# A change to a kernel

A Trainium2 kernel in raw Bass. Each change is traced through the code before it is run; then its result is given, and at the end why.

## The inputs

From the reference program:

~~~python
D_MODEL = 1024
BATCH = 1
SEQ = 1024
DEPTH = 1
CHUNK = 64
LEFT_CHUNKS = 8
BAND = LEFT_CHUNKS + 1
N_MEM = 256
D_MIX = D_MODEL
ATT_HEADS = 8
ATT_HEAD_DIM = 64
D_ATT = ATT_HEADS * ATT_HEAD_DIM
CONV_GROUPS = 8
CONV_GROUP_DIM = 64
D_CONV = CONV_GROUPS * CONV_GROUP_DIM
CONV_W = 3
MAX_REL = 256
N_REL = 2 * MAX_REL + 1
D_IN_PROJ = 3 * D_ATT + 3 * D_CONV
X_HEADS = 4
X_HEAD_DIM = 128
D_X = X_HEADS * X_HEAD_DIM
N_EXPERTS = 32
TOP_K = 4
D_FF = D_MODEL
SWIGLU_LIMIT = 7.0
SWIGLU_ALPHA = 1.702
EXPERT_BLOCK = 128
EPS = 1e-6
NEG_INF = -1e30
kernel_name = "hybrid_chunk_attn_shortconv_memxattn_moe"
_drawn_inputs = setup_inputs
def setup_inputs(seed: int = 0) -> dict:
    key = jax.random.key(seed)
    ks = jax.random.split(key, 26)
    f32 = jnp.float32
    def nrm(k, shape, scale):
        return jax.random.normal(k, shape, f32) * scale
    def gain(k, shape):
        return 1.0 + 0.1 * jax.random.normal(k, shape, f32)
    L = DEPTH
    return {
        "x": nrm(ks[0], (BATCH, SEQ, D_MODEL), 1.0),
        "mem": nrm(ks[1], (BATCH, N_MEM, D_MODEL), 1.0),
        "norm_mix_g": gain(ks[2], (L, D_MODEL)),
        "w_in": nrm(ks[3], (L, D_MODEL, D_IN_PROJ), D_MODEL ** -0.5),
        "q_norm_g": gain(ks[4], (L, ATT_HEAD_DIM)),
        "k_norm_g": gain(ks[5], (L, ATT_HEAD_DIM)),
        "rel_bias": nrm(ks[6], (L, ATT_HEADS, N_REL), 0.5),
        "conv_w": nrm(ks[7], (L, CONV_W, D_CONV), 0.5),
        "out_norm_a_g": gain(ks[8], (L, D_ATT)),
        "out_norm_b_g": gain(ks[9], (L, D_CONV)),
        "w_out": nrm(ks[10], (L, D_MIX, D_MODEL), D_MIX ** -0.5),
        "norm_xattn_g": gain(ks[11], (L, D_MODEL)),
        "norm_mem_g": gain(ks[12], (L, D_MODEL)),
        "w_xq": nrm(ks[13], (L, D_MODEL, D_X), D_MODEL ** -0.5),
        "w_xkv": nrm(ks[14], (L, D_MODEL, 2 * D_X), D_MODEL ** -0.5),
        "xq_norm_g": gain(ks[15], (L, X_HEAD_DIM)),
        "xk_norm_g": gain(ks[16], (L, X_HEAD_DIM)),
        "w_xo": nrm(ks[17], (L, D_X, D_MODEL), D_X ** -0.5),
        "norm_ffn_g": gain(ks[18], (L, D_MODEL)),
        "w_router": nrm(ks[19], (L, D_MODEL, N_EXPERTS), D_MODEL ** -0.5),
        "b_router": nrm(ks[20], (L, N_EXPERTS), 0.01),
        "w_gate_up": nrm(ks[21], (L, N_EXPERTS, D_MODEL, 2 * D_FF), D_MODEL ** -0.5),
        "b_gate_up": nrm(ks[22], (L, N_EXPERTS, 2 * D_FF), 0.02),
        "w_down": nrm(ks[23], (L, N_EXPERTS, D_FF, D_MODEL), D_FF ** -0.5),
        "b_down": nrm(ks[24], (L, N_EXPERTS, D_MODEL), 0.02),
    }
def setup_inputs(seed=0):
    import zlib
    import numpy as np
    out = dict(_drawn_inputs(seed))
    spreads = {}
    factors = {'b_gate_up': 6.836, 'b_down': 7.877}
    for name, (base, spread) in spreads.items():
        noise = np.random.default_rng([zlib.crc32(name.encode()), seed]).standard_normal(out[name].shape)
        drawn = base * np.exp(spread * noise) if base else spread * noise
        out[name] = __import__('jax').numpy.asarray(drawn.astype(out[name].dtype))
    for name, factor in factors.items():
        out[name] = (out[name] * factor).astype(out[name].dtype)
    return out
~~~

## The kernel

This version passes the check below. Parts that the changes do not touch are left out, as marked.

~~~python
from contextlib import ExitStack
import numpy as np
import concourse.bass as bass
import concourse.mybir as mybir
from concourse.alu_op_type import AluOpType as ALU
ACT = mybir.ActivationFunctionType
F32 = mybir.dt.float32
I32 = mybir.dt.int32
U32 = mybir.dt.uint32
AX_X = mybir.AxisListType.X
P = 128
D = 1024
KD = D // P
SEQ = 1024
# ... lines 15 to 20 left out
CS = CONV // P
# ... lines 22 to 29 left out
XH, XD = 4, 128
D_X = XH * XD
E = 32
TOPK = 4
FF = 1024
FS = FF // P
# ... lines 36 to 38 left out
UNIT = 256
UB = UNIT // P
# ... lines 41 to 44 left out
        self.nc, self.at = nc, base
# ... lines 46 to 58 left out
    m.ident = s.put("ident", [P, P])
    m.ones = s.put("ones", [P, P])
    m.before = s.put("before", [P, P])
    m.g_mix = s.put("g_mix", [P, KD])
    m.g_x = s.put("g_x", [P, KD])
    m.g_ffn = s.put("g_ffn", [P, KD])
# ... lines 65 to 80 left out
    m.ybT = s.put("ybT", [P, CS, SEQ])
# ... lines 82 to 102 left out
def phase_a(nc, m, d, sem, psum):
    trp = psum("a_tr", [P, 2, 512])
# ... lines 105 to 108 left out
    consts = sem("a_consts")
# ... lines 110 to 118 left out
    x_sq, x_ms, x_h, x_tr = sem("x_sq"), sem("x_ms"), sem("x_h"), sem("x_tr")
# ... lines 120 to 130 left out
    def rows(ap, t):
        return ap[bass.ds(t * P, P), :]
    with nc.Block() as block:
        @block.sync
        def _(sp):
# ... lines 136 to 152 left out
            for b in range(2):
                sp.dma_start(m.xin[b][:], rows(d.x, b)).then_inc(x_in[b], 16)
            with sp.Fori(0, TILES // 2 - 1) as i:
                for b in range(2):
                    seen = sp.snap(2 * i + (b + 1))
                    sp.wait_ge(x_tr, seen)
                    sp.dma_start(m.xin[b][:], rows(d.x, 2 * i + (b + 2))).then_inc(x_in[b], 16)
            m.n_gains = 16 * n_gains
        @block.gpsimd
        def _(pool):
            nc.gpsimd.memset(m.ident[:], 0.0).then_inc(consts, 1)
            nc.gpsimd.memset(m.ones[:], 1.0).then_inc(consts, 1)
            pool.wait_ge(consts, 2)
            nc.gpsimd.affine_select(out=m.ident[:], in_=m.ident[:], compare_op=ALU.not_equal, fill=1.0, base=0,
                                    pattern=[[-1, P]], channel_multiplier=1).then_inc(consts, 1)
            nc.gpsimd.affine_select(out=m.before[:], in_=m.ones[:], compare_op=ALU.is_gt, fill=0.0, base=0,
                                    pattern=[[1, P]], channel_multiplier=-1).then_inc(consts, 1)
# ... lines 170 to 188 left out
        def _(pe):
            pe.wait_ge(consts, 4)
# ... lines 191 to 217 left out
            def transpose_x(b, t1):
# ... lines 219 to 222 left out
                last.then_inc(x_tr, 1)
# ... lines 224 to 266 left out
            with pe.Fori(0, TILES // 2 - 1) as i:
                count = [pe.snap(2 * i + j) for j in (1, 2, 3)]
# ... lines 269 to 273 left out
        def _(act):
            act.sem_inc(kT_a, 1)
            act.wait_ge(gains, m.n_gains)
            def norm(b, landed, t1, sq, ms, h):
# ... lines 278 to 282 left out
                nc.scalar.activation(m.xin[b][:], m.xin[b][:], ACT.Copy, scale=m.ss[:, b, :]).then_inc(h, 1)
            def copy_out(b, gain, tr, t1, done):
                act.wait_ge(tr, t1)
                for k in range(KD // 2, KD):
                    last = nc.scalar.activation(m.hT[b][:, k, :], trp[:, 1, (k % 4) * P:(k % 4 + 1) * P], ACT.Copy,
                                                scale=gain[:, k:k + 1])
# ... lines 289 to 292 left out
            for b in range(MT):
# ... lines 294 to 299 left out
                nc.scalar.activation(m.kxT[:, :, b * P:(b + 1) * P], trp[:, 0, :].rearrange("p (h t) -> p h t", h=XH),
                                     ACT.Copy, scale=m.g_xk[:]).then_inc(m_kT, 1)
# ... lines 302 to 309 left out
            def tile(b, t, t1, t2, dma1, more):
# ... lines 311 to 331 left out
                nc.scalar.activation(m.kT[:, :, bass.ds(t * P, P)], trp[:, 1, :].rearrange("p (h t) -> p h t", h=PAIRS),
                                     ACT.Copy, scale=m.g_k[:]).then_inc(kT_a, 1)
            norm(0, (x_in[0], 16), 1, x_sq, x_ms, x_h)
            copy_out(0, m.g_mix, x_tr, 1, hT_a)
            with act.Fori(0, TILES // 2 - 1) as i:
                count = [act.snap(2 * i + j) for j in (1, 2, 3)]
# ... lines 338 to 343 left out
        def _(dve):
            nc.vector.memset(m.u[:, :, 0:CONV_W - 1], 0.0).then_inc(qT_v, 1)
            for c in (2, 3):
                dve.sem_inc(cv_free[c], 1)
# ... lines 348 to 366 left out
            for b in range(MT):
# ... lines 368 to 372 left out
                nc.vector.tensor_tensor(m.qn[:, 0:D_X].rearrange("p (h e) -> p h e", h=XH),
                                        qkp[:, 0, :].rearrange("p (h e) -> p h e", h=XH),
                                        m.ssqk[:, 0:XH].unsqueeze(2).to_broadcast([P, XH, XD]),
                                        ALU.mult).then_inc(m_kn, 1)
            def conv(c, t1):
# ... lines 378 to 383 left out
                nc.vector.scalar_tensor_tensor(m.ct[:], u[:, 1:P + 1], m.conv_w[:, 1, c:c + 1], m.ct[:], ALU.mult, ALU.add)
                dve.drain()
                nc.vector.scalar_tensor_tensor(m.ct[:], u[:, 0:P], m.conv_w[:, 0, c:c + 1], m.ct[:], ALU.mult, ALU.add)
                dve.drain()
                nc.vector.tensor_tensor(m.ybr[:, c, :], cvv[:, c % 2, 0, :], m.ct[:], ALU.mult).then_inc(cv_y[c], 1)
                nc.vector.tensor_copy(u[:, 0:2], u[:, P:P + 2]).then_inc(cv_free[c], 1)
                dve.drain()
            def tile(b, t, t1, t2, more):
# ... lines 392 to 395 left out
                if more:
                    copy_out(1 - b, m.g_mix, x_tr, t2, hT_v)
# ... lines 398 to 404 left out
                nc.vector.tensor_scalar(m.rb[:], sbp[:, 0:P], 1.0 / CONV, EPS, ALU.mult, ALU.add)
# ... lines 406 to 408 left out
                nc.vector.tensor_tensor(m.qn[:].rearrange("p (h e) -> p h e", h=16),
                                        qkp[:].rearrange("p a (h e) -> p (a h) e", e=HEAD),
                                        m.ssqk[:].unsqueeze(2).to_broadcast([P, 16, HEAD]), ALU.mult).then_inc(qn_v, 1)
                dve.wait_ge(brs_a, t1)
                for c in range(CS):
                    nc.vector.scalar_tensor_tensor(m.ybT[:, c, bass.ds(t * P, P)], m.ybr[:, c, :], m.g_b[:, c:c + 1],
                                                   m.rb[:], ALU.mult, ALU.mult)
                dve.wait_ge(qk_tr, t1)
                nc.vector.tensor_scalar(m.qT[:, :, bass.ds(t * P, P)], trp[:, 0, :].rearrange("p (h t) -> p h t", h=PAIRS),
                                        m.g_q[:], None, ALU.mult).then_inc(qT_v, 1)
            norm(0, 1, x_sq, x_ms)
            copy_out(0, m.g_mix, x_tr, 1, hT_v)
            with dve.Fori(0, TILES // 2 - 1) as i:
                count = [dve.snap(2 * i + j) for j in (1, 2, 3)]
                for b in range(2):
# ... lines 424 to 436 stand in the diff
STEADY = BAND_TILES
def spans(start, n):
    out, at = [], start
    while at < start + n:
        to = min(start + n, (at // 512 + 1) * 512)
        out.append((at, to))
        at = to
    return out
class Tile:
    def __init__(self, t, l, n, bands):
        self.t, self.m, self.l, self.n, self.bands = t, t, l, n, bands
        self.first = isinstance(t, int) and t == 0
def phase_b(nc, m, d, sem, psum):
# ... lines 450 to 458 left out
    sqq = yaT[:].rearrange("p k t -> p (k t)")
    qxn = oxT[:].rearrange("p h t -> p (h t)")
    assert s.at <= m.wide + 4 * KD * N_IN
    s.at = m.own
    qz = s.put("qz", [P, HEADS, P])
    ybs = s.put("ybs", [P, CS, P])
# ... lines 465 to 474 left out
    half = s.put("half", [P, XH])
    small = s.put("small", [P, 32])
    nm, rs = small[:, 0:8], small[:, 8:16]
    ssa, ssx, ssr = small[:, 16:17], small[:, 17:18], small[:, 18:19]
    ssq, nmx, rsx = small[:, 20:24], small[:, 24:28], small[:, 28:32]
    pw = s.put("pw", [P, 8])
    lg = qxn[:, TOPK * E:(TOPK + 1) * E]
    top = s.put("top", [P, 8])
    topi = s.put("topi", [P, 8], U32)
    topf = s.put("topf", [P, TOPK])
    eids = s.put("eids", [P, E])
    oneh = s.put("oneh", [P, TOPK, E])
    ohp = qxn[:, 0:TOPK * E].rearrange("p (k e) -> p k e", k=TOPK)
    mask = s.put("mask", [P, E])
    gsum = s.put("gsum", [P, 8])
    slotf = s.put("slotf", [P, TOPK])
    tok = s.put("tok", [P, TOPK])
    sloti = s.put("sloti", [P, TOPK], I32)
    pay = s.put("pay", [P, TOPK, 2], I32)
    assert s.at <= nc.sbuf_usable_end, s.at
    att = psum("b_att", [P, 2048])
    ps, ptp, po = att[:, 0:WINDOW], att[:, 1024:1024 + WINDOW], att[:, 1024 + WINDOW:1024 + WINDOW + P]
# ... lines 497 to 499 left out
    bias_in, consts, b_small = sem("b_bias"), sem("b_consts"), sem("b_small")
    zeroed, pads = sem("b_zeroed"), sem("b_pads")
    met_v, met_p = sem("b_met_v"), sem("b_met_p")
# ... lines 503 to 505 left out
    yb_p, x_in, x2_in = sem("yb_p"), sem("bx_in"), sem("x2_in")
    sqa_a, msa_v, pwa_p, ya_v, ta_mm, yaT_v = (sem(x) for x in ("sqa_a", "msa_v", "pwa_p", "ya_v", "ta_mm", "yaT_v"))
    pr_mm, x2_v = ([sem(f"{n}{i}") for i in range(2)] for n in ("pr_mm", "x2_v"))
    sq2_a, th_mm, hT_v, hT_a = (sem(x) for x in ("sq2_a", "th_mm", "bhT_v", "bhT_a"))
    xq_mm, sqq_a, msq_v, pwq_p, qxn_v, tq_mm, qxT_a = (
        sem(x) for x in ("xq_mm", "sqq_a", "msq_v", "pwq_p", "qxn_v", "tq_mm", "qxT_a"))
    sx_mm, mxx_v, exx_a, px_v, tx_mm, pxT_v, pxT_a, vx_mm, oxT_a = (
        sem(x) for x in ("sx_mm", "mxx_v", "exx_a", "px_v", "tx_mm", "pxT_v", "pxT_a", "vx_mm", "oxT_a"))
    xo_mm, x3_v = ([sem(f"{n}{i}") for i in range(2)] for n in ("xo_mm", "x3_v"))
    sq3_a, ms3_v, pw3_p, h3_a, tr_mm, rT_v, rT_a = (
        sem(x) for x in ("sq3_a", "ms3_v", "pw3_p", "h3_a", "tr_mm", "rT_v", "rT_a"))
    rt_mm, lg_v, top_v, eg_a, mask_v, rk_mm, slot_v, scat = (
        sem(x) for x in ("rt_mm", "lg_v", "top_v", "eg_a", "mask_v", "rk_mm", "slot_v", "scat"))
    x3_out, h3_out = sem("x3_out"), sem("h3_out")
    def after(eng, what, tile, times=1):
        if not tile.first:
            eng.wait_ge(what, tile.m * times)
    def run(eng, steps):
        def cycle(tiles):
            for name, i, lag in ORDER:
                if name in steps and tiles[lag]:
                    steps[name](i, tiles[lag])
        def at(c):
            return [Tile(t, t - 1 if t > 1 else None, t + 1, min(t + 1, BAND_TILES)) if 0 <= t < TILES else None
                    for t in range(c, c - LAGS - 1, -1)]
        for c in range(STEADY):
            cycle(at(c))
        with eng.Fori(STEADY, TILES) as c:
            v = [eng.snap(c + 1 - k) for k in range(LAGS + 3)]
            cycle([Tile(v[k + 1], v[k + 2], v[k], BAND_TILES) for k in range(LAGS + 1)])
        for c in range(TILES, TILES + LAGS):
            cycle(at(c))
    def rows(tile):
        return bass.ds(tile.t * P, P)
    with nc.Block() as block:
        @block.sync
        def _(sp):
# ... lines 543 to 550 left out
            def load_x(i, tile):
                if not tile.first:
# ... lines 553 to 555 left out
                sp.dma_start(xa[:], d.x[rows(tile), :]).then_inc(x_in, 16)
            def carry(i, tile):
                sp.wait_ge(x2_v[1], tile.n)
                if tile.first:
                    sp.wait_ge(pads, 16 * 2 * (PAD // P))
                else:
                    after(sp, x3_out, tile, 16)
                    after(sp, tr_mm, tile)
                    after(sp, h3_a, tile)
                sp.dma_start(xb[:], xa[:]).then_inc(x2_in, 16)
            def project_x(i, tile):
                if i == 1:
                    sp.wait_ge(x3_v[1], tile.n)
                    sp.dma_start(d.out[rows(tile), :], xb[:]).then_inc(x3_out, 16)
            def turn_r(i, tile):
                sp.wait_ge(h3_a, tile.n)
                sp.dma_start(d.h[rows(tile), :], sq).then_inc(h3_out, 16)
            run(sp, {"project_b": lambda i, tile: load_x(i, tile) if i == 0 else None, "project_x": project_x,
                     "turn_r": turn_r, "query": lambda i, tile: carry(i, tile) if i == 1 else None})
# ... lines 575 to 577 left out
        def _(pool):
            nc.gpsimd.memset(qz[:], 0.0).then_inc(zeroed, 1)
            nc.gpsimd.memset(half[:], -0.5).then_inc(consts, 1)
            nc.gpsimd.memset(m.seen[:], 0.0).then_inc(consts, 1)
            nc.gpsimd.iota(eids[:], [[1, E]], base=0, channel_multiplier=0, allow_small_or_imprecise_dtypes=True).then_inc(consts, 1)
            nc.gpsimd.iota(tok[:], [[0, TOPK]], base=0, channel_multiplier=1, allow_small_or_imprecise_dtypes=True).then_inc(consts, 1)
            pool.dma_start(w_r[:], d.w_router.rearrange("(k p) n -> p k n", p=P)).then_inc(b_small, 16)
            pool.dma_start(b_r[:], d.b_router.rearrange("(a n) -> a n", a=1).to_broadcast([P, E])).then_inc(b_small, 16)
            nc.gpsimd.memset(xb[:], 0.0).then_inc(zeroed, 1)
            pool.wait_ge(zeroed, 2)
            for b in range(PAD // P):
# ... lines 589 to 600 stand in the diff
            def norm_q(i, tile):
                pool.wait_ge(msq_v, tile.n)
                nc.gpsimd.tensor_tensor(pw[:, 4:8], ssq, half[:], ALU.pow).then_inc(pwq_p, 1)
            def turn_r(i, tile):
                pool.wait_ge(ms3_v, tile.n)
                nc.gpsimd.tensor_tensor(pw[:, 2:3], ssr, half[:, 0:1], ALU.pow).then_inc(pw3_p, 1)
            def rank(i, tile):
                pool.wait_ge(slot_v, tile.n)
                pool.sem_inc(met_p, 1)
# ... lines 610 to 616 stand in the diff
        def _(pe):
            def scores(h, tile):
                if h % 4 == 0:
                    pe.wait_ge(qz_v[h // 4], tile.n)
                if h:
                    pe.wait_ge(sc_v[h - 1], tile.n)
                else:
                    after(pe, sc_v[HEADS - 1], tile)
                for a, b in spans(0, tile.bands * P):
                    key = (tile.t - (tile.bands - 1)) * P + a
                    last = nc.tensor.matmul(ps[:, a:b], qz[:, h, :], m.kT[:, h // 2, bass.ds(key, b - a)],
                                            start=True, stop=True)
                last.then_inc(sc_mm[h], 1)
            def turn_p(h, tile):
# ... lines 631 to 633 left out
                else:
                    after(pe, o_v[HEADS - 1], tile)
                for j in range(tile.bands):
                    last = nc.tensor.transpose(ptp[:, j * P:(j + 1) * P], p[h % 2][:, j * P:(j + 1) * P], m.ident[:])
                last.then_inc(at_mm[h], 1)
            def values(h, tile):
                pe.wait_ge(pt_a[h], tile.n)
                for j in range(tile.bands):
                    last = nc.tensor.matmul(po, pt[:, j * P:(j + 1) * P],
                                            m.v[:, tile.t - (tile.bands - 1) + j, (h // 2) * P:(h // 2 + 1) * P],
                                            start=(j == 0), stop=(j == tile.bands - 1))
                last.then_inc(av_mm[h], 1)
            def turn_a(i, tile):
                pe.wait_ge(ya_v, tile.n)
                for k in range(CS):
                    last = nc.tensor.transpose(ptp[:, k * P:(k + 1) * P], o[:, k * P:(k + 1) * P], m.ident[:])
                last.then_inc(ta_mm, 1)
            def project_b(c, tile):
                pe.wait_ge(yb_p, tile.n)
                pe.wait_ge(w_in[0], 16)
                if c:
                    after(pe, qxT_a, tile)
                for k in range(CS):
                    nc.tensor.matmul(X[:, c * 512:(c + 1) * 512], ybs[:, k, :], w_out[:, CS + k, c * 512:(c + 1) * 512],
                                     start=(k == 0), stop=False)
            def project_a(c, tile):
# ... lines 660 to 663 left out
                last.then_inc(pr_mm[c], 1)
            def turn_h(i, tile):
# ... lines 666 to 677 left out
            def turn_q(i, tile):
# ... lines 679 to 682 left out
            def scores_x(i, tile):
# ... lines 684 to 689 left out
            def turn_x(i, tile):
                pe.wait_ge(px_v, tile.n)
                for j in range(XH * MT):
                    last = nc.tensor.transpose(Y[:, j * P:(j + 1) * P],
                                               px[:, j // MT, (j % MT) * P:(j % MT + 1) * P], m.ident[:])
                last.then_inc(tx_mm, 1)
# ... lines 696 to 703 left out
            def project_x(c, tile):
# ... lines 705 to 710 left out
            def turn_r(i, tile):
# ... lines 712 to 723 left out
            def rank(i, tile):
# ... lines 725 to 727 left out
            pe.wait_ge(consts, 4)
# ... lines 729 to 733 left out
        def _(act):
            def scores(h, tile):
# ... lines 736 to 738 left out
            def turn_p(h, tile):
# ... lines 740 to 745 left out
            def norm_a(i, tile):
# ... lines 747 to 750 left out
            def turn_h(i, tile):
# ... lines 752 to 756 left out
            def query(i, tile):
                if i:
                    act.wait_ge(xq_mm, tile.n)
                    nc.scalar.activation(sqq, X[:, 0:D_X], ACT.Square).then_inc(sqq_a, 1)
            def turn_q(i, tile):
                act.wait_ge(tq_mm, tile.n)
                nc.scalar.activation(qxT[:], X[:, 512:1024].rearrange("p (h t) -> p h t", h=XH), ACT.Copy,
                                     scale=m.g_xq[:]).then_inc(qxT_a, 1)
            def scores_x(i, tile):
# ... lines 766 to 770 left out
            def turn_x(i, tile):
                act.wait_ge(tx_mm, tile.n)
                nc.scalar.copy(pxT[:, 4:8, :], Y[:, 512:1024].rearrange("p (j t) -> p j t", j=4)).then_inc(pxT_a, 1)
# ... lines 774 to 776 left out
            def turn_r(i, tile):
# ... lines 778 to 784 left out
                nc.scalar.activation(sq, xb[:], ACT.Copy, scale=pw[:, 2:3]).then_inc(h3_a, 1)
# ... lines 786 to 793 left out
        def _(dve):
            def mean(ap, n):
                return nc.vector.tensor_scalar(ap, ap, 1.0 / n, EPS, ALU.mult, ALU.add)
            def stage(i, tile):
# ... lines 798 to 804 left out
            def scores(h, tile):
# ... lines 806 to 810 left out
                dve.sem_inc(met_v, 1)
# ... lines 812 to 815 left out
                nc.vector.tensor_scalar(nm[:, h:h + 1], nm[:, h:h + 1], -1.0, None, ALU.mult).then_inc(sc_v[h], 1)
            def values(h, tile):
                dve.wait_ge(ex_a[h], tile.n)
                nc.vector.reciprocal(rs[:, h:h + 1], rs[:, h:h + 1])
                dve.drain()
                dve.wait_ge(av_mm[h], tile.n)
                if h == 0:
                    after(dve, ta_mm, tile)
                nc.vector.tensor_scalar(o[:, h * HEAD:(h + 1) * HEAD], po[:, (h % 2) * HEAD:(h % 2 + 1) * HEAD],
                                        rs[:, h:h + 1], None, ALU.mult).then_inc(o_v[h], 1)
            def norm_a(i, tile):
                dve.wait_ge(sqa_a, tile.n)
                mean(ssa, D_ATT).then_inc(msa_v, 1)
            def scale_a(i, tile):
                dve.wait_ge(pwa_p, tile.n)
                nc.vector.tensor_scalar(o[:], o[:], pw[:, 0:1], None, ALU.mult).then_inc(ya_v, 1)
            def turn_a(i, tile):
# ... lines 833 to 836 left out
            def project_a(c, tile):
                dve.wait_ge(pr_mm[c], tile.n)
                dve.wait_ge(x_in, tile.n * 16)
                at = slice(c * 512, (c + 1) * 512)
                nc.vector.tensor_tensor(xa[:, at], X[:, at], xa[:, at], ALU.add).then_inc(x2_v[c], 1)
            def turn_h(i, tile):
# ... lines 843 to 846 left out
            def norm_q(i, tile):
# ... lines 848 to 854 left out
                nc.vector.tensor_scalar(ssq, ssq, 1.0 / XD, ssx, ALU.mult, ALU.add).then_inc(msq_v, 1)
                dve.wait_ge(pwq_p, tile.n)
                nc.vector.tensor_tensor(qxn.rearrange("p (h e) -> p h e", h=XH),
                                        X[:, 0:D_X].rearrange("p (h e) -> p h e", h=XH),
                                        pw[:, 4:8].unsqueeze(2).to_broadcast([P, XH, XD]), ALU.mult).then_inc(qxn_v, 1)
            def scores_x(i, tile):
# ... lines 861 to 863 left out
                nc.vector.tensor_scalar(nmx, nmx, -1.0, None, ALU.mult).then_inc(mxx_v, 1)
            def weigh_x(i, tile):
# ... lines 866 to 871 left out
            def turn_x(i, tile):
                dve.wait_ge(tx_mm, tile.n)
                nc.vector.tensor_copy(pxT[:, 0:4, :], Y[:, 0:512].rearrange("p (j t) -> p j t", j=4)).then_inc(pxT_v, 1)
            def project_x(c, tile):
# ... lines 876 to 878 left out
                nc.vector.tensor_tensor(xb[:, at], Y[:, at], xb[:, at], ALU.add).then_inc(x3_v[c], 1)
            def turn_r(i, tile):
# ... lines 881 to 886 left out
            def route(i, tile):
# ... lines 888 to 893 left out
                nc.vector.tensor_scalar(gsum[:, 0:1], top[:, 0:1], -1.0, None, ALU.mult).then_inc(top_v, 1)
                nc.vector.max_index(topi[:], top[:], lg)
                dve.drain()
                nc.vector.tensor_copy(topf[:], topi[:, 0:TOPK])
                dve.drain()
                nc.vector.tensor_tensor(oneh[:], eids[:].unsqueeze(1).to_broadcast([P, TOPK, E]),
                                        topf[:].unsqueeze(2).to_broadcast([P, TOPK, E]), ALU.is_equal)
                dve.drain()
                nc.vector.reduce_sum(mask[:], oneh[:].rearrange("p k e -> p e k"), AX_X).then_inc(mask_v, 1)
            def rank(i, tile):
                after(dve, scat, tile, 16 * TOPK)
# ... lines 905 to 908 left out
                nc.vector.tensor_scalar(pay[:, :, 1].bitcast(F32), gsum[:, 4:8], gsum[:, 2:3], None, ALU.mult)
                dve.wait_ge(rk_mm, tile.n)
                nc.vector.tensor_tensor(ohp, oneh[:], Y[:, 512:512 + E].unsqueeze(1).to_broadcast([P, TOPK, E]), ALU.mult)
                nc.vector.tensor_tensor(m.seen[:], m.seen[:], mask[:], ALU.add)
                dve.drain()
                nc.vector.reduce_sum(slotf[:], ohp, AX_X)
                nc.vector.tensor_scalar(tok[:], tok[:], float(P), None, ALU.add)
                dve.drain()
                nc.vector.scalar_tensor_tensor(slotf[:], topf[:], float(SEQ), slotf[:], ALU.mult, ALU.add)
# ... lines 918 to 923 left out
            dve.wait_ge(zeroed, 2)
            dve.wait_ge(consts, 4)
            dve.wait_ge(b_small, 32)
            run(dve, {"stage": stage, "scores": scores, "values": values, "norm_a": norm_a, "scale_a": scale_a,
                      "turn_a": turn_a, "project_a": project_a, "turn_h": turn_h, "norm_q": norm_q,
                      "scores_x": scores_x, "weigh_x": weigh_x, "turn_x": turn_x, "project_x": project_x,
                      "turn_r": turn_r, "route": route, "rank": rank})
# ... lines 931 to 937 stand in the diff
    w = [s.put(f"w{i}", [P, KD, SLOT_COLS]) for i in range(SLOTS)]
    xg = s.put("xg", [P, UB, D])
    xT = s.put("xT", [P, KD, UNIT])
    aT = s.put("aT", [P, FS, UNIT])
    yT = s.put("yT", [P, KD, UNIT])
    y = s.put("y", [P, UB, D])
    g = [s.put(f"g{i}", [P, UNIT]) for i in range(2)]
    sg = [s.put(f"sg{i}", [P, UNIT]) for i in range(2)]
    li = [s.put(f"li{i}", [P, UNIT]) for i in range(2)]
# ... lines 947 to 951 left out
    idx = s.put("idx", [P, UB, 2], I32)
    cur = s.put("cur", [P, UB, 2], I32)
# ... lines 954 to 962 left out
    tint = s.put("tint", [P, FIELDS], I32)
    nint = s.put("nint", [1, 2], I32)
    tab = s.put("tab", [1, P * FIELDS], I32)
    assert s.at <= nc.sbuf_usable_end, s.at
    gup = psum("c_gu", [P, 4, 512])
    trp = psum("c_tr", [P, 2, 512])
    yp = psum("c_y", [P, 2, 512])
    raw_in, consts, cnt_mm, tab_v, tab_out, tab_in, nint_v = (
# ... lines 971 to 977 stand in the diff
    y_tr, y_v = ([sem(f"{n}{i}") for i in range(2 * UB)] for n in ("y_tr", "y_v"))
    scat, met_p = sem("c_scat"), sem("c_met_p")
    def load(eng, col, most):
        return eng.value_load(tab[0:1, bass.ds(col, 1)], min_val=0, max_val=most)
    def n_units(eng):
# ... lines 983 to 988 stand in the diff
            rows = d.b_gate_up.rearrange("e (j c) -> (e j) c", j=FS)
            sp.dma_start(rawg[:], rows.rearrange("(r p) c -> p r c", p=P)).then_inc(raw_in, 16)
            rows = d.b_down.rearrange("e (j c) -> (e j) c", j=KD)
            sp.dma_start(rawd[:], rows.rearrange("(r p) c -> p r c", p=P)).then_inc(raw_in, 16)
            def weights(i, e):
                if i < GU_SLOTS:
# ... lines 995 to 1004 left out
            count = n_units(sp)
            with sp.Fori(1, count) as u:
                e = load(sp, u * FIELDS, E - 1)
                before = sp.snap(u)
                for i in range(SLOTS):
                    sp.wait_ge(gu_mm[2 * i + 1] if i < GU_SLOTS else dn_mm[4 * (i - GU_SLOTS) + 3], before)
                    weights(i, e)
        @block.gpsimd
        def _(pool):
# ... lines 1014 to 1045 stand in the diff
            pe.wait_ge(clear_v, 1)
            nc.tensor.matmul(yp[:, 0, 0:E], m.ones[:], m.seen[:], start=True, stop=True).then_inc(cnt_mm, 1)
            for r in range(2):
                nc.tensor.transpose(gup[:, 0, r * P:(r + 1) * P], rawg[:, r, 0:2 * P:2], m.ident[:])
                nc.tensor.transpose(gup[:, 1, r * P:(r + 1) * P], rawg[:, r, 1:2 * P:2], m.ident[:])
# ... lines 1051 to 1069 stand in the diff
                    if c == 0:
                        pe.wait_ge(w_in[i], w1)
                    if j >= 4:
                        pe.wait_ge(l_v[j - 4], u1)
                    for half in range(2):
                        for k in range(KD):
                            last = nc.tensor.matmul(gup[:, j % 4, half * UNIT:half * UNIT + n],
# ... lines 1077 to 1084 stand in the diff
                    if i == 0:
                        pe.wait_ge(a_v[FS - 1], u1)
                    if i < 4:
                        pe.wait_ge(l_v[4 + i], u1)
                    else:
                        pe.wait_ge(yT_a[i - 4], u1)
                    for k in range(FS):
# ... lines 1092 to 1147 stand in the diff
            dve.drain()
            for r in range(2, SEQ // UNIT):
                nc.vector.scalar_tensor_tensor(nun[:], cnt[:], float(r * UNIT), nun[:], ALU.is_gt, ALU.add)
                dve.drain()
            nc.vector.tensor_tensor_scan(cum[:], one[:], nun[:], 0.0, ALU.mult, ALU.add)
            dve.drain()
            expert, before, many, first, width = (tcol[:, i:i + 1] for i in range(5))
# ... lines 1155 to 1157 left out
            nc.vector.tensor_tensor(tmp[:], le[:], nun[:], ALU.mult)
# ... lines 1159 to 1164 left out
            nc.vector.tensor_tensor(tmp[:], le[:], cnt[:], ALU.mult)
            nc.vector.tensor_scalar(expert, expert, float(E - 1), None, ALU.min)
            nc.vector.tensor_scalar(before, before, float(UNIT), 0.0, ALU.mult, ALU.max)
            dve.drain()
            nc.vector.reduce_sum(many, tmp[:], AX_X)
            nc.vector.scalar_tensor_tensor(first, expert, float(SEQ), before, ALU.mult, ALU.add)
            dve.drain()
            nc.vector.tensor_tensor(many, many, before, ALU.subtract)
            nc.vector.tensor_scalar(first, first, float(E * SEQ - UNIT), None, ALU.min)
            dve.drain()
            nc.vector.tensor_scalar(many, many, 0.0, float(SEQ), ALU.max, ALU.min)
            dve.drain()
            nc.vector.tensor_scalar(width, many, float(WIDTHS[0]), None, ALU.is_gt)
            dve.drain()
            for n in WIDTHS[1:-1]:
                nc.vector.scalar_tensor_tensor(width, many, float(n), width, ALU.is_gt, ALU.add)
                dve.drain()
            for i, col in enumerate((expert, first, many, width)):
                nc.vector.tensor_copy(tint[:, i:i + 1], col)
            dve.drain()
            nc.vector.tensor_copy(nint[0:1, 0:1], cum[0:1, E - 1:E]).then_inc(nint_v, 1)
            dve.sem_inc(tab_v, 1)
            dve.wait_ge(braw_mm, 1)
            nc.vector.tensor_copy(bg[:], gup[:, 0, 0:2 * P])
# ... lines 1189 to 1203 stand in the diff
                for j in range(FS):
                    dve.wait_ge(gu_mm[j], u1)
                    nc.vector.tensor_scalar(g[j % 2][:], gup[:, j % 4, 0:UNIT], bg[:, bass.ds(e * FS + j, 1)], LIMIT,
                                            ALU.add, ALU.min).then_inc(g_v[j], 1)
                    nc.vector.tensor_scalar(li[j % 2][:], gup[:, j % 4, UNIT:2 * UNIT], bl[:, bass.ds(e * FS + j, 1)],
                                            LIMIT + 1.0, ALU.add, ALU.min).then_inc(l_v[j], 1)
                    dve.drain()
                    nc.vector.scalar_tensor_tensor(li[j % 2][:], li[j % 2][:], 1.0 - LIMIT, g[j % 2][:], ALU.max, ALU.mult)
# ... lines 1212 to 1226 stand in the diff
        sems, banks = [], []
        def sem(name):
            sems.append(nc.alloc_semaphore(name))
            return sems[-1]
        with ExitStack() as stack:
            phase(nc, m, d, sem, lambda name, shape: stack.enter_context(nc.psum_tensor(name, shape, F32)))
        nc.all_engine_barrier()
        nc.clear_and_free_semaphores(sems)
        nc.all_engine_barrier()
def kernel(**inputs):
# ... lines 1237 to 1246 left out
    d.out = nc.dram_tensor("out_0", (SEQ + PAD, D), F32, kind="ExternalOutput").ap()
    d.h = nc.dram_tensor("h_rows", (SEQ + PAD, D), F32).ap()
    d.slots = nc.dram_tensor("slots", (E * SEQ, 2), I32).ap()
    d.band = nc.dram_tensor("band", (P, HEADS * (WINDOW + P) + 1), F32).ap()
    d.units = nc.dram_tensor("units", (P, FIELDS), I32).ap()
    build(nc, d)
    r = run_bass_kernel_spmd(nc, [arrays], core_ids=[0])
    return r.results[0]["out_0"][:SEQ].reshape(1, SEQ, D)
~~~

## The check

Each version is built for the chip and then run in the instruction-level simulator with its race detector on. The run must end, and the outputs must be finite and agree with the reference within bounds. A version can fail by a data race, a semaphore race, a deadlock, NaN or inf, wrong values, a read of memory that it has not written, or a refusal by the build. The simulator fills memory that was never written with NaN and refuses most reads of bytes that still belong to an earlier tile.

## Change 1, to the kernel above

~~~diff
--- before.py
+++ after.py
@@ -424,13 +424,13 @@
                     tile(b, 2 * i + b, count[b], count[b + 1], True)
             for b in range(2):
                 tile(b, TILES - 2 + b, TILES - 1 + b, TILES + b, b == 0)
-ORDER = [("stage", 0, 0), ("turn_q", 0, 2), ("turn_p", 6, 1), ("rank", 0, 3), ("values", 6, 1),
-         ("scores", 0, 0), ("stage", 1, 0), ("project_b", 0, 1), ("turn_p", 7, 1), ("scores", 1, 0),
-         ("scores_x", 0, 2), ("values", 7, 1), ("norm_a", 0, 1), ("turn_p", 0, 0), ("project_b", 1, 1), ("scale_a", 0, 1),
-         ("values", 0, 0), ("scores", 2, 0), ("weigh_x", 0, 2), ("turn_a", 0, 1), ("turn_x", 0, 2),
+ORDER = [("stage", 0, 0), ("turn_p", 6, 1), ("rank", 0, 3), ("values", 6, 1),
+         ("scores", 0, 0), ("stage", 1, 0), ("project_b", 0, 1), ("turn_q", 0, 2), ("turn_p", 7, 1), ("scores", 1, 0),
+         ("values", 7, 1), ("scores_x", 0, 2), ("norm_a", 0, 1), ("turn_p", 0, 0), ("project_b", 1, 1),
+         ("scale_a", 0, 1), ("weigh_x", 0, 2), ("values", 0, 0), ("scores", 2, 0), ("turn_a", 0, 1), ("turn_x", 0, 2),
          ("project_a", 0, 1), ("turn_p", 1, 0), ("values_x", 0, 2), ("values", 1, 0), ("scores", 3, 0),
-         ("project_a", 1, 1), ("turn_p", 2, 0), ("project_x", 0, 2), ("values", 2, 0), ("scores", 4, 0),
-         ("turn_h", 0, 1), ("turn_p", 3, 0), ("project_x", 1, 2), ("values", 3, 0), ("scores", 5, 0),
+         ("project_a", 1, 1), ("convolved", 0, 0), ("turn_p", 2, 0), ("project_x", 0, 2), ("values", 2, 0),
+         ("scores", 4, 0), ("turn_h", 0, 1), ("turn_p", 3, 0), ("project_x", 1, 2), ("values", 3, 0), ("scores", 5, 0),
          ("query", 0, 1), ("turn_p", 4, 0), ("turn_r", 0, 2), ("values", 4, 0), ("scores", 6, 0),
          ("query", 1, 1), ("turn_p", 5, 0), ("route", 0, 2), ("values", 5, 0), ("norm_q", 0, 1), ("scores", 7, 0)]
 LAGS = 3
@@ -589,12 +589,11 @@
                 at = slice(SEQ + b * P, SEQ + (b + 1) * P)
                 pool.dma_start(d.out[at, :], xb[:]).then_inc(pads, 16)
                 pool.dma_start(d.h[at, :], xb[:]).then_inc(pads, 16)
-            def values(h, tile):
-                if h == 6:
-                    if not tile.first:
-                        after(pool, pr_mm[1], tile)
-                        pool.sem_inc(met_p, 1)
-                    nc.gpsimd.tensor_copy(ybs[:], m.ybT[:, :, rows(tile)]).then_inc(yb_p, 1)
+            def convolved(i, tile):
+                if not tile.first:
+                    after(pool, pr_mm[1], tile)
+                    pool.sem_inc(met_p, 1)
+                nc.gpsimd.tensor_copy(ybs[:], m.ybT[:, :, rows(tile)]).then_inc(yb_p, 1)
             def norm_a(i, tile):
                 pool.wait_ge(msa_v, tile.n)
                 nc.gpsimd.tensor_tensor(pw[:, 0:1], ssa, half[:, 0:1], ALU.pow).then_inc(pwa_p, 1)
@@ -610,7 +609,7 @@
                 for k in range(TOPK):
                     pool.indirect_dma_start(d.slots[:], bass.IndirectOffsetOnAxis(ap=sloti[:, k:k + 1], axis=0),
                                             pay[:, k, :], None).then_inc(scat, 16)
-            run(pool, {"values": values, "norm_a": norm_a, "norm_q": norm_q, "turn_r": turn_r, "rank": rank})
+            run(pool, {"convolved": convolved, "norm_a": norm_a, "norm_q": norm_q, "turn_r": turn_r, "rank": rank})
             pool.wait_ge(scat, 16 * TOPK * TILES)
             pool.wait_ge(pads, 16 * 2 * (PAD // P))
         @block.tensor
@@ -931,7 +930,7 @@
 SLOT_COLS = 512
 GU_SLOTS = 2 * FF // SLOT_COLS
 SLOTS = GU_SLOTS + D // SLOT_COLS
-WIDTHS = (128, 160, 192, 224, 256)
+WIDTHS = (128, 144, 160, 176, 192, 208, 224, 240, 256)
 FIELDS = 4
 def phase_c(nc, m, d, sem, psum):
     s = Map(nc, m.small_end)
@@ -971,7 +970,7 @@
         sem(x) for x in ("raw_in", "c_consts", "cnt_mm", "tab_v", "tab_out", "tab_in", "nint_v"))
     braw_mm, bias_v, clear_v = sem("braw_mm"), sem("bias_v"), sem("clear_v")
     w_in = [sem(f"c_w{i}") for i in range(SLOTS)]
-    idx_in, cur_p, xg_in = sem("idx_in"), sem("cur_p"), sem("xg_in")
+    idx_in, cur_p, xg_in = sem("idx_in"), sem("cur_p"), [sem(f"xg_in{b}") for b in range(UB)]
     x_tr, xT_c = [sem(f"x_tr{i}") for i in range(4)], [sem(f"xT_c{i}") for i in range(4)]
     gu_mm, g_v, sg_a, l_v, a_v = ([sem(f"{n}{j}") for j in range(FS)] for n in ("gu_mm", "g_v", "sg_a", "l_v", "a_v"))
     dn_mm, yT_a = ([sem(f"{n}{i}") for i in range(KD)] for n in ("dn_mm", "yT_a"))
@@ -983,6 +982,8 @@
         eng.wait_ge(tab_in, 16)
         eng.wait_ge(nint_v, 1)
         return eng.value_load(nint[0:1, 0:1], min_val=E, max_val=MAX_UNITS)
+    def width_of(eng, unit):
+        return load(eng, unit * FIELDS + 3, len(WIDTHS) - 1)
     with nc.Block() as block:
         @block.sync
         def _(sp):
@@ -1014,32 +1015,44 @@
             nc.gpsimd.iota(row[:], [[0, 1]], base=0, channel_multiplier=1, allow_small_or_imprecise_dtypes=True).then_inc(consts, 1)
             nc.gpsimd.iota(ef[:], [[1, E]], base=0, channel_multiplier=0, allow_small_or_imprecise_dtypes=True).then_inc(consts, 1)
             nc.gpsimd.memset(one[:], 1.0).then_inc(consts, 1)
-            nc.gpsimd.memset(xg[:], 0.0).then_inc(consts, 1)
-            pool.wait_ge(consts, 4)
-            count = n_units(pool)
-            def gather(u, u1):
-                first = load(pool, u * FIELDS + 1, E * SEQ - UNIT)
-                many = load(pool, u * FIELDS + 2, SEQ)
+            def slots_of(first, u1):
                 pool.dma_start(idx[:], d.slots[bass.ds(first, UNIT), :].rearrange("(b p) c -> p b c", p=P)).then_inc(idx_in, 16)
                 pool.wait_ge(idx_in, 16 * u1)
                 pool.sem_inc(met_p, 1)
-                pool.indirect_dma_start(xg[:, 0, :], None, d.h[:], bass.IndirectOffsetOnAxis(ap=idx[:, 0, 0:1], axis=0)).then_inc(xg_in, 16)
-                pool.indirect_dma_start(xg[:, 1, :], None, d.h[:], bass.IndirectOffsetOnAxis(ap=idx[:, 1, 0:1], axis=0)).then_inc(xg_in, 16)
-            gather(0, 1)
+            def gather(b):
+                pool.indirect_dma_start(xg[:, b, :], None, d.h[:], bass.IndirectOffsetOnAxis(ap=idx[:, b, 0:1], axis=0)).then_inc(xg_in[b], 16)
+            def scatter(b):
+                pool.indirect_dma_start(d.out[:], bass.IndirectOffsetOnAxis(ap=cur[:, b, 0:1], axis=0), y[:, b, :],
+                                        None, compute_op=ALU.add).then_inc(scat, 16)
+            slots_of(0, 1)
+            for b in range(UB):
+                gather(b)
+            count = n_units(pool)
             with pool.Fori(0, count) as u:
                 u1 = pool.snap(u + 1)
                 pool.wait_ge(x_tr[3], u1)
                 pool.sem_inc(met_p, 1)
                 nc.gpsimd.tensor_copy(cur[:], idx[:]).then_inc(cur_p, 1)
                 pool.wait_ge(cur_p, u1)
-                gather(u1, u + 2)
+                slots_of(load(pool, u1 * FIELDS + 1, E * SEQ - UNIT), u + 2)
+                gather(0)
+                with pool.If(width_of(pool, u1) == 0):
+                    pool.sem_inc(xg_in[1], 16)
+                with pool.Else():
+                    gather(1)
+                pool.wait_ge(y_v[0], u1)
+                pool.wait_ge(y_v[1], u1)
+                pool.sem_inc(met_p, 1)
+                scatter(0)
+                pool.wait_ge(y_v[2], u1)
                 pool.wait_ge(y_v[3], u1)
-                pool.sem_inc(met_p, 1)
-                for b in range(UB):
-                    pool.indirect_dma_start(d.out[:], bass.IndirectOffsetOnAxis(ap=cur[:, b, 0:1], axis=0), y[:, b, :],
-                                            None, compute_op=ALU.add).then_inc(scat, 16)
+                with pool.If(width_of(pool, u) == 0):
+                    pool.sem_inc(scat, 16)
+                with pool.Else():
+                    scatter(1)
                 pool.wait_ge(scat, 16 * UB * u1)
-            pool.wait_ge(xg_in, 32 * count + 32)
+            pool.wait_ge(xg_in[0], 16 * count + 16)
+            pool.wait_ge(xg_in[1], 16 * count + 16)
         @block.tensor
         def _(pe):
             pe.wait_ge(raw_in, 32)
@@ -1051,19 +1064,22 @@
                 last = nc.tensor.transpose(gup[:, 2, r * P:(r + 1) * P], rawd[:, r, :], m.ident[:])
             last.then_inc(braw_mm, 1)
             pe.wait_ge(bias_v, 1)
-            count = n_units(pe)
-            def turn_x(u1, first=False):
-                pe.wait_ge(xg_in, 32 * u1)
-                for q in range(4):
-                    b, k0 = q // 2, (q % 2) * 4
-                    if q >= 2:
-                        pe.wait_ge(xT_c[q - 2], u1)
-                    elif not first:
-                        pe.wait_ge(xT_c[q + 2], u1 - 1)
-                    for k in range(4):
-                        last = nc.tensor.transpose(trp[:, q % 2, k * P:(k + 1) * P],
-                                                   xg[:, b, (k0 + k) * P:(k0 + k + 1) * P], m.ident[:])
-                    last.then_inc(x_tr[q], 1)
+            def turn_x(q, u1):
+                for k in range(4):
+                    last = nc.tensor.transpose(trp[:, q % 2, k * P:(k + 1) * P],
+                                               xg[:, q // 2, ((q % 2) * 4 + k) * P:((q % 2) * 4 + k + 1) * P], m.ident[:])
+                last.then_inc(x_tr[q], 1)
+            def turn_y(q, u1):
+                if q % 2:
+                    pe.wait_ge(yT_a[7], u1)
+                else:
+                    pe.wait_ge(yT_a[3], u1)
+                if q >= 2:
+                    pe.wait_ge(y_v[q - 2], u1)
+                for i in range(4):
+                    last = nc.tensor.transpose(yp[:, q % 2, i * P:(i + 1) * P],
+                                               yT[:, (q % 2) * 4 + i, (q // 2) * P:(q // 2 + 1) * P], m.ident[:])
+                last.then_inc(y_tr[q], 1)
             def gate_up(n, u1, w1):
                 for j in range(FS):
                     i, c = j * 2 * P // SLOT_COLS, j * 2 * P % SLOT_COLS
@@ -1077,8 +1093,8 @@
                                                     w[i][:, k, c + half:c + 2 * P:2], xT[:, k, 0:n],
                                                     start=(k == 0), stop=(k == KD - 1))
                     last.then_inc(gu_mm[j], 1)
-            def down(n, u1, w1):
-                for i in range(KD):
+            def down(n, u1, w1, slices):
+                for i in slices:
                     s_, c = GU_SLOTS + i * P // SLOT_COLS, i * P % SLOT_COLS
                     if c == 0:
                         pe.wait_ge(w_in[s_], w1)
@@ -1092,56 +1108,84 @@
                         last = nc.tensor.matmul(gup[:, i % 4, 0:n], w[s_][:, k, c:c + P], aT[:, k, 0:n],
                                                 start=(k == 0), stop=(k == FS - 1))
                     last.then_inc(dn_mm[i], 1)
-            turn_x(1, True)
+            def unit(n, u1, w1, next_one):
+                gate_up(n, u1, w1)
+                pe.wait_ge(xg_in[0], next_one[1])
+                turn_x(0, u1)
+                turn_x(1, u1)
+                down(n, u1, w1, range(6))
+                turn_y(0, u1)
+                down(n, u1, w1, range(6, 7))
+                if n > P:
+                    turn_y(2, u1)
+                else:
+                    pe.sem_inc(y_tr[2], 1)
+                down(n, u1, w1, range(7, 8))
+                pe.wait_ge(xg_in[1], next_one[1])
+                pe.wait_ge(xT_c[0], next_one[0])
+                pe.wait_ge(xT_c[1], next_one[0])
+                with pe.If(next_one[2] == 0):
+                    pe.sem_inc(x_tr[2], 1)
+                    pe.sem_inc(x_tr[3], 1)
+                with pe.Else():
+                    turn_x(2, u1)
+                    turn_x(3, u1)
+                turn_y(1, u1)
+                if n > P:
+                    turn_y(3, u1)
+                else:
+                    pe.sem_inc(y_tr[3], 1)
+            def by_width(width, some, body):
+                if len(some) == 1:
+                    return body(some[0][1])
+                half = len(some) // 2
+                with pe.If(width < some[half][0]):
+                    by_width(width, some[:half], body)
+                with pe.Else():
+                    by_width(width, some[half:], body)
+            for q in range(2 * UB):
+                pe.wait_ge(xg_in[q // 2], 16)
+                if q >= 2:
+                    pe.wait_ge(xT_c[q - 2], 1)
+                turn_x(q, 1)
+            count = n_units(pe)
             with pe.Fori(0, count) as u:
-                u1 = pe.snap(u + 1)
-                w1 = pe.snap(16 * u + 16)
-                width = load(pe, u * FIELDS + 3, len(WIDTHS) - 1)
-                for q in range(4):
+                u1, u2 = pe.snap(u + 1), pe.snap(u + 2)
+                w1, w2 = pe.snap(16 * u + 16), pe.snap(16 * u + 32)
+                width, next_width = width_of(pe, u), width_of(pe, u1)
+                for q in range(2 * UB):
                     pe.wait_ge(xT_c[q], u1)
-                for v, n in enumerate(WIDTHS):
-                    with pe.If(width == v):
-                        gate_up(n, u1, w1)
-                turn_x(u + 2)
-                for v, n in enumerate(WIDTHS):
-                    with pe.If(width == v):
-                        down(n, u1, w1)
-                for q in range(2 * UB):
-                    b, i0 = q // 2, (q % 2) * 4
-                    pe.wait_ge(yT_a[i0 + 3], u1)
-                    if q >= 2:
-                        pe.wait_ge(y_v[q - 2], u1)
-                    for i in range(4):
-                        last = nc.tensor.transpose(yp[:, q % 2, i * P:(i + 1) * P],
-                                                   yT[:, i0 + i, b * P:(b + 1) * P], m.ident[:])
-                    last.then_inc(y_tr[q], 1)
+                by_width(width, list(enumerate(WIDTHS)), lambda n: unit(n, u1, w1, (u2, w2, next_width)))
         @block.scalar
         def _(act):
+            def copy_x(q, u1):
+                act.wait_ge(x_tr[q], u1)
+                for k in range(4):
+                    last = nc.scalar.activation(xT[:, 4 + k, (q // 2) * P:(q // 2 + 1) * P], trp[:, 1, k * P:(k + 1) * P],
+                                                ACT.Copy, scale=m.g_ffn[:, 4 + k:5 + k])
+                last.then_inc(xT_c[q], 1)
+            copy_x(1, 1)
+            copy_x(3, 1)
             count = n_units(act)
-            def copy_x(u1):
-                for q in (1, 3):
-                    act.wait_ge(x_tr[q], u1)
-                    for k in range(4):
-                        last = nc.scalar.activation(xT[:, 4 + k, (q // 2) * P:(q // 2 + 1) * P], trp[:, 1, k * P:(k + 1) * P],
-                                                    ACT.Copy, scale=m.g_ffn[:, 4 + k:5 + k])
-                    last.then_inc(xT_c[q], 1)
-            copy_x(1)
             with act.Fori(0, count) as u:
                 u1 = act.snap(u + 1)
                 e = load(act, u * FIELDS, E - 1)
                 for j in range(FS):
                     act.wait_ge(g_v[j], u1)
                     nc.scalar.activation(sg[j % 2][:], g[j % 2][:], ACT.Sigmoid, scale=ALPHA).then_inc(sg_a[j], 1)
-                copy_x(u + 2)
+                u2 = act.snap(u + 2)
+                copy_x(1, u2)
                 for i in range(KD):
                     act.wait_ge(dn_mm[i], u1)
                     nc.scalar.activation(yT[:, i, :], gup[:, i % 4, 0:UNIT], ACT.Identity,
                                          bias=bd[:, bass.ds(e * KD + i, 1)]).then_inc(yT_a[i], 1)
+                copy_x(3, u2)
         @block.vector
         def _(dve):
-            nc.vector.memset(gup[:], 0.0).then_inc(clear_v, 1)
+            nc.vector.memset(gup[:], 0.0)
+            nc.vector.memset(yp[:], 0.0).then_inc(clear_v, 1)
             dve.wait_ge(cnt_mm, 1)
-            dve.wait_ge(consts, 4)
+            dve.wait_ge(consts, 3)
             nc.vector.tensor_copy(cnt[:], yp[:, 0, 0:E])
             dve.drain()
             nc.vector.tensor_scalar(nun[:], cnt[:], float(UNIT), 1.0, ALU.is_gt, ALU.add)
@@ -1189,15 +1233,20 @@
             nc.vector.tensor_scalar(bl[:], gup[:, 1, 0:2 * P], 1.0, None, ALU.add)
             nc.vector.tensor_copy(bd[:], gup[:, 2, 0:2 * P]).then_inc(bias_v, 1)
             dve.drain()
+            def copy_x(q, u1):
+                dve.wait_ge(x_tr[q], u1)
+                for k in range(4):
+                    last = nc.vector.tensor_scalar(xT[:, k, (q // 2) * P:(q // 2 + 1) * P], trp[:, 0, k * P:(k + 1) * P],
+                                                   m.g_ffn[:, k:k + 1], None, ALU.mult)
+                last.then_inc(xT_c[q], 1)
+            def weigh(q, u1):
+                b, at = q // 2, (q % 2) * 512
+                dve.wait_ge(y_tr[q], u1)
+                nc.vector.tensor_scalar(y[:, b, at:at + 512], yp[:, q % 2, :], cur[:, b, 1:2].bitcast(F32), None,
+                                        ALU.mult).then_inc(y_v[q], 1)
+            copy_x(0, 1)
+            copy_x(2, 1)
             count = n_units(dve)
-            def copy_x(u1):
-                for q in (0, 2):
-                    dve.wait_ge(x_tr[q], u1)
-                    for k in range(4):
-                        last = nc.vector.tensor_scalar(xT[:, k, (q // 2) * P:(q // 2 + 1) * P], trp[:, 0, k * P:(k + 1) * P],
-                                                       m.g_ffn[:, k:k + 1], None, ALU.mult)
-                    last.then_inc(xT_c[q], 1)
-            copy_x(1)
             with dve.Fori(0, count) as u:
                 u1 = dve.snap(u + 1)
                 e = load(dve, u * FIELDS, E - 1)
@@ -1212,15 +1261,14 @@
                     dve.drain()
                     dve.wait_ge(sg_a[j], u1)
                     nc.vector.tensor_tensor(aT[:, j, :], li[j % 2][:], sg[j % 2][:], ALU.mult).then_inc(a_v[j], 1)
-                copy_x(u + 2)
+                u2 = dve.snap(u + 2)
+                copy_x(0, u2)
                 dve.wait_ge(cur_p, u1)
-                if True:
-                    dve.wait_ge(scat, 16 * UB * u)
-                for q in range(2 * UB):
-                    b, at = q // 2, (q % 2) * 512
-                    dve.wait_ge(y_tr[q], u1)
-                    nc.vector.tensor_scalar(y[:, b, at:at + 512], yp[:, q % 2, :], cur[:, b, 1:2].bitcast(F32), None,
-                                            ALU.mult).then_inc(y_v[q], 1)
+                weigh(0, u1)
+                weigh(2, u1)
+                copy_x(2, u2)
+                weigh(1, u1)
+                weigh(3, u1)
 def build(nc, d):
     m = lay_out(nc)
     for phase in (phase_a, phase_b, phase_c):
~~~

### Trace

1. The hunks, in the diff's order.
- `ORDER`: `turn_q` (lag 2) moves from before `("rank", 0, 3)` to after `("project_b", 0, 1)`. `scores_x` and `weigh_x` shift by a place, and `convolved` (lag 0) is new. This touches X, Y, `qxn`, `ybs`.
- Pool `values` becomes `convolved`: `ybs`, `yb_p`, `pr_mm[1]`.
- `WIDTHS` grows to nine entries. `xg_in` splits into two semaphores. `width_of` is added.
- Pool, phase c: the `xg` memset goes, and gather and scatter of block 1 become conditional with `sem_inc` of 16.
- PE: `unit`, `turn_y`, `by_width`, and a skipped `turn_x(2)`/`turn_x(3)`.
- Scalar and vector: `copy_x` per quarter, `weigh`, the `scat` wait removed, a `yp` memset added, `consts` 4 becomes 3.

2. `convolved`. It writes `ybs` for tile t in cycle t after `after(pool, pr_mm[1], tile)`, so `pr_mm[1]` must be at least t, meaning tile t-1. In cycle t, `project_a(1, lag 1)` is tile t-1 and stands earlier in `ORDER`. Its pool need, `norm_a`, is also earlier. The Trainium skill's TensorE page says matmuls complete in program order, so `project_b`'s reads of `ybs` are over by then. Neither a race nor a cycle arises here.

3. `project_b(0, 1)` now precedes `turn_q(0, 2)`. Does its write of `X[:, 0:512]` overtake `norm_q`'s read of X for the previous tile? The `c == 0` path waits only for `yb_p` and `w_in[0]`. However, `scores(0, 0)` earlier in the cycle has `after(pe, sc_v[HEADS - 1], tile)`, and DVE runs `scores(7, 0)` after `norm_q(0, 1)`. In cycle 8 there is no lag-0 tile. There PE `values(6)` waits for `pt_a[6]`, which the scalar engine issues after its own `scores(7)`, whose wait is left out. In cycles 1 to 7 the X read is ordered by the printed line.

4. `X[:, 512:1024]`: `turn_q` writes it, and `project_b(1, 1)` has `after(pe, qxT_a, tile)`. `turn_q` still comes before it, and the open group of `project_b(0)` sits in the other bank. That pair holds.

5. What does `turn_q` read, and who else writes those bytes? It transposes `qxn`, written by DVE `norm_q` with `.then_inc(qxn_v, 1)`. Two aliases are printed: `lg = qxn[:, TOPK * E:(TOPK + 1) * E]` and `ohp = qxn[:, 0:TOPK * E]`. `ohp` is therefore `qxn` columns 0 to 127, head 0 of the cross-attention query. DVE `rank` writes it: `nc.vector.tensor_tensor(ohp, oneh[:], Y[:, 512:512 + E]...)`, after `dve.wait_ge(rk_mm, tile.n)`.

6. By hand, first cycle with a lag-3 tile, cycle 3. At the end of cycle 2, `norm_q(0, 1)` (tile 1) fills all 512 columns of `qxn`. In cycle 3, `rank(0, 3)` is tile 0 and `turn_q(0, 2)` is tile 1.
- Old order: PE ran `turn_q` tile 1, then `rank` tile 0 with `rk_mm`. The DVE wait for `rk_mm` >= 1 therefore proved that PE had finished reading `qxn` before `ohp` was written.
- New order: PE runs `rank` (`rk_mm` = 1), `values(6)`, `scores(0)`, `project_b(0)`, then `turn_q`. DVE is released at `rk_mm` = 1 and writes `ohp` while `turn_q` is still ahead.

7. Does anything else order the `ohp` write against the transpose? From DVE to PE, `scores(0)` waits for `qz_v[0]`, whose DVE producer can only be `stage(0)`, ahead of `rank`, and for `sc_v[7]` of the previous tile. `project_b(0)` waits for pool and weights. `scores(1)`, which waits for `sc_v[0]`, comes after `turn_q`. From PE to DVE, `rk_mm` is now raised too early. The body of `turn_q` (lines 679 to 682) is left out, but its natural wait, `qxn_v`, is raised before `ohp` is written. The two accesses are unordered: a DVE write and a PE read of the same 128 columns. Even when DVE finishes first, which its order makes likely, head 0 of the query is replaced by routing products. The middle cycles repeat this: cycle 5 pairs `rank` of tile 2 with `turn_q` of tile 3.

8. Remaining places, phase c. Skipped quarters: before `pe.sem_inc(x_tr[2], 1)` PE waits for `xT_c[0]` and `xT_c[1]`, which prove that the transposes of quarters 0 and 1 and the whole of `gate_up` are over. So pool's `x_tr[3]` wait still guards `xg` and `idx`. `copy_x(2)` then copies stale finite data into columns that n = 128 never multiplies.

9. The removed `scat` wait on DVE: pool ends each trip with `pool.wait_ge(scat, 16 * UB * u1)` before the next `cur_p`, and DVE waits for `cur_p` before `weigh`. `y` and `cur` remain guarded. `scat` needs its full 32 per trip on either branch, so mixed increments cannot satisfy it early.

10. Counts. `xg_in[b]` reaches 16 at the start and 32 in trip 0, matching `w2 = 16 * u + 32` and the final `16 * count + 16`. Width is a sum of eight comparisons, 0 to 8, within `len(WIDTHS) - 1`. Unit 0 starts at slot 0 because every expert has at least one unit. The `xg` memset is not missed, as both blocks are gathered first, and DVE's `consts` 3 matches three increments.

11. Hang check in a trip: the order gather, `turn_x(0)`/`turn_x(1)`, `down`, `turn_y(0)`, `weigh(0)`, `turn_y(2)`, `weigh(2)`, `x_tr[2]`, `copy_x(2)`, `turn_y(1)`, `weigh(1)`, `turn_y(3)` has each wait met by an earlier action. `yp` bank reuse in the next unit lies behind `a_v[FS - 1]`, which DVE issues after `weigh(3)`.

12. Weighing. The one fault found is `ohp` over `qxn` once `turn_q` follows `rank`. It is met in phase b at cycle 3, before any phase c code, and holds on every schedule as an unordered pair. The forecast is that the race detector reports it. Wrong values would follow if the pair were ordered by an unseen line. A pass would need a hidden guard, which the printed lines make unlikely.

Verdict before the run: it fails with a data race (chance of passing: 6 in 100).

### Result

The version failed with a data race.

~~~text
RaceCondition: Single-core race (core 0)
READ(oxT_1557) without proper synchronization with prior op WRITE(oxT_1557) which is DVE instruction #543, but this READ is only synchronized with DVE instructions through #539.
Prior Instruction I-4178 : DVE TensorTensor wait:S[rk_mm]>=1 out=[dt.float32@oxT_1557_set:[[512, 128], [1, 128]]] in=[dt.float32@oneh_1575_set:[[128, 128], [1, 128]], dt.float32@b_y_set+512:[[1024, 128], [0, 4], [1, 32]]] op=AluOpType.mult 
Current Instruction I-2250 :  PE Matmult wait:S[qxn_v]>=2 out=[dt.float32@b_x_set+512:[[1024, 128], [1, 128]]] in=[dt.float32@ident_49_set:[[128, 128], [1, 128]], dt.float32@oxT_1557_set:[[512, 128], [1, 128]]] start_tensor_calc=True stop_tensor_calc=True is_transpose=True tile_size=(128, 128) tile_position=(0, 0) 
~~~

## Trying a fix

Steps 5 to 7 found it: DVE #543 is the `ohp` write released by `rk_mm` >= 1, and PE I-2250 is tile 1's `turn_q` transpose of aliased `qxn` (`oxT_1557`), waiting for `qxn_v` >= 2. `turn_q` must stand before `rank`.

~~~diff
--- before.py
+++ after.py
@@ -425,6 +425,6 @@
             for b in range(2):
                 tile(b, TILES - 2 + b, TILES - 1 + b, TILES + b, b == 0)
-ORDER = [("stage", 0, 0), ("turn_p", 6, 1), ("rank", 0, 3), ("values", 6, 1),
-         ("scores", 0, 0), ("stage", 1, 0), ("project_b", 0, 1), ("turn_q", 0, 2), ("turn_p", 7, 1), ("scores", 1, 0),
+ORDER = [("stage", 0, 0), ("turn_p", 6, 1), ("turn_q", 0, 2), ("rank", 0, 3), ("values", 6, 1),
+         ("scores", 0, 0), ("stage", 1, 0), ("project_b", 0, 1), ("turn_p", 7, 1), ("scores", 1, 0),
          ("values", 7, 1), ("scores_x", 0, 2), ("norm_a", 0, 1), ("turn_p", 0, 0), ("project_b", 1, 1),
          ("scale_a", 0, 1), ("weigh_x", 0, 2), ("values", 0, 0), ("scores", 2, 0), ("turn_a", 0, 1), ("turn_x", 0, 2),
~~~

PE again finishes its `qxn` reads before `rank` raises `rk_mm`, so the DVE write of `ohp` follows them in every cycle. Moving `rank` instead would put its DVE read of Y behind `sc_v[0]`. No count or space changes. `turn_q` stays behind `turn_p(6)`, a harmless new pair. The main risk is a phase c fault hidden until now, in the conditional quarters or mixed increments. Chance of passing: 77 in 100.

The patched version stopped with an error in the simulator.

~~~text
RuntimeError: Attempt to update semaphore #119 xg_in1 but it's being used by a software dma
~~~

### A second try, on top of the first

The first try cured its race; a fault it hid now shows. `xg_in1` is the second `xg_in` semaphore, which `gather(1)` gives to a Pool DMA. The message names #119 but no instruction; the printed engine update of that semaphore is `pool.sem_inc(xg_in[1], 16)`, added by the change for a narrow next unit. The Pool wait for `x_tr[3]` follows PE's wait for `xg_in[1]`, so the earlier gather had landed; likely the claim outlasts the transfer. `pool.sem_inc(scat, 16)` is the same slip. Each skipped branch must raise its count by a DMA. Sixteen rows of the same block keep the count of 16, the buffers and the guards, while most of the transfer stays skipped. Separate skip semaphores would need waits with counts kept per branch.

~~~diff
--- before.py
+++ after.py
@@ -1020,8 +1020,8 @@
                 pool.wait_ge(idx_in, 16 * u1)
                 pool.sem_inc(met_p, 1)
-            def gather(b):
-                pool.indirect_dma_start(xg[:, b, :], None, d.h[:], bass.IndirectOffsetOnAxis(ap=idx[:, b, 0:1], axis=0)).then_inc(xg_in[b], 16)
-            def scatter(b):
-                pool.indirect_dma_start(d.out[:], bass.IndirectOffsetOnAxis(ap=cur[:, b, 0:1], axis=0), y[:, b, :],
+            def gather(b, n=P):
+                pool.indirect_dma_start(xg[0:n, b, :], None, d.h[:], bass.IndirectOffsetOnAxis(ap=idx[0:n, b, 0:1], axis=0)).then_inc(xg_in[b], 16)
+            def scatter(b, n=P):
+                pool.indirect_dma_start(d.out[:], bass.IndirectOffsetOnAxis(ap=cur[0:n, b, 0:1], axis=0), y[0:n, b, :],
                                         None, compute_op=ALU.add).then_inc(scat, 16)
             slots_of(0, 1)
@@ -1038,5 +1038,5 @@
                 gather(0)
                 with pool.If(width_of(pool, u1) == 0):
-                    pool.sem_inc(xg_in[1], 16)
+                    gather(1, 16)
                 with pool.Else():
                     gather(1)
@@ -1048,5 +1048,5 @@
                 pool.wait_ge(y_v[3], u1)
                 with pool.If(width_of(pool, u) == 0):
-                    pool.sem_inc(scat, 16)
+                    scatter(1, 16)
                 with pool.Else():
                     scatter(1)
~~~

Only DMAs now raise `xg_in[1]` and `scat`, still by 16 per branch, so every wait keeps its value. The short gather writes bytes that PE's waits already guard. The short scatter adds finite stale `y` through slots past `many`, which the kernel before the change also scattered, so they likely name padding rows. The risks are a refusal of sixteen-row indirect DMAs, or another fault in the remaining conditional quarters. Chance of passing: 72 in 100.

The patched version passed the check.

The run confirms the order `turn_q`, then `rank`, and the 16-row transfers; it was not made on a chip. Both faults are cured with no new wait. Given up are `turn_q`'s place behind `project_b` and 16 of 128 rows in each skipped transfer. Moving `ohp` out of `qxn` would keep that place. "Each skipped branch must raise its count by a DMA" is too strong: waits with counts kept per branch could serve. What the short scatter adds is not a stale `y` but one that `weigh` writes in each trip, for a narrow unit from `yp` banks that still hold block 0. That the slots past `many` name padding rows rests on lines left out.

## Why change 1 failed

The overview page of the Trainium skill gives the rule: engines run independently and synchronize only through semaphores. Before the change PE's program order, with `turn_q` ahead of `rank`, let the DVE wait for `rk_mm` cover the read of `qxn` too. A chip would be harmed too: the first query head can become routing products (not run).

The second rule is shown by the simulator: an engine may not raise a semaphore that a software DMA uses. The skill's DMA page likewise asks for a dedicated one. The counts that the waits expect are the same with the plain increments as with the 16-row transfers, and whether a chip would be harmed by the plain increments was not run.

The trace in hindsight. Steps 5 to 7 decided the race: the aliases, then cycle 3 worked by hand. Step 1 is off in one detail on which nothing rests: `weigh_x` moves ahead of two entries, `values` of head 0 and `scores` of head 2, not by one place. Step 7 guessed that `turn_q` waits for `qxn_v` and that `stage` raises `qz_v`; the message confirms the first. Step 3 leaned on left-out waits for cycle 8.

Steps 9 and 10 checked the counts of `scat` and `xg_in[b]` but not who raises them, so the second fault was missed: with the race gone, the simulator refused the engine's increment of `xg_in1`. The patched version replaces both plain increments of 16 by 16-row transfers; the one on `scat` was never refused by itself.

To carry over. When a step moves in an engine's issue order, list every buffer it reads with all aliases, and check whether another engine's wait on a neighbouring step's semaphore was what proved that read finished. When a transfer becomes conditional, check who may raise its semaphore as well as the count.
